# A change to a kernel

A Trainium2 kernel in raw Bass. Each change is traced through the code before it is run; then its result is given, and at the end why.

## The inputs

From the reference program:

~~~python
D_MODEL = 1024
BATCH = 1
SEQ = 256
DEPTH = 2
CHUNK = 64
N_MEM = 256
NORM_EPS = 1e-6
NEG_BIG = -1e30
GATE_CLIP = 60.0
MIX_WIDTH = D_MODEL
POOL_WIDTH = MIX_WIDTH // 2
POOL_WINDOWS = (2, 4, 8, 16)
POOL_GROUPS = len(POOL_WINDOWS)
POOL_GROUP_DIM = POOL_WIDTH // POOL_GROUPS
REC_WIDTH = MIX_WIDTH - POOL_WIDTH
REC_EXPAND = 128
REC_HEADS = REC_WIDTH // REC_EXPAND
REC_HEAD_DIM = REC_WIDTH // REC_HEADS
ATT_HEADS = 16
ATT_HEAD_DIM = MIX_WIDTH // ATT_HEADS
BAND_CHUNKS = 8
BAND = (BAND_CHUNKS + 1) * CHUNK
REL_CLIP = 256
MEM_HEADS = 4
MEM_HEAD_DIM = D_MODEL // MEM_HEADS
FF_DIM = 4 * D_MODEL
N_EVEN = (DEPTH + 1) // 2
N_ODD = DEPTH // 2
N_A_LAYERS = DEPTH // 2
N_B_LAYERS = DEPTH - N_A_LAYERS
HEAD_DIM = 64
SB_HEADS = D_MODEL // HEAD_DIM
SWA_Q_HEADS = D_MODEL // HEAD_DIM
SWA_KV_HEADS = 4
SWA_GROUP = SWA_Q_HEADS // SWA_KV_HEADS
WINDOW = 128
Q_BLOCK = 128
D_FF = 2816
ROPE_THETA = 10000.0
RMS_EPS = 1e-6
FFN_RES_SCALE = 0.5
def setup_inputs(seed=0):
    out = dict(first_inputs(seed))
    for name, value in second_inputs(seed + 1).items():
        if name != "x":
            out[name + "_2"] = value
    return out
def setup_inputs(seed=0):
    import zlib
    import numpy as np
    out = dict(_drawn_inputs(seed))
    spreads = {}
    factors = {'rec_out_gain': 2.774,
     'rel_bias': 4.163,
     'ffn1_norm_2': 8.0,
     'mix_norm_2': 8.0,
     'ffn2_norm_2': 8.0,
     'kv_norm_2': 8.0,
     'swa_sinks_2': 200.0,
     'final_norm_2': 23.749}
    for name, (base, spread) in spreads.items():
        noise = np.random.default_rng([zlib.crc32(name.encode()), seed]).standard_normal(out[name].shape)
        drawn = base * np.exp(spread * noise) if base else spread * noise
        out[name] = __import__('jax').numpy.asarray(drawn.astype(out[name].dtype))
    for name, factor in factors.items():
        out[name] = (out[name] * factor).astype(out[name].dtype)
    return out
~~~

## The kernel

This version passes the check below. Parts that the changes do not touch are left out, as marked.

~~~python
from contextlib import ExitStack
import numpy as np
import concourse.bass as bass
from concourse import mybir
P = 128
S = 256
TB = S // P
D = 1024
KT = D // P
CH = 256
RAW = 3
RING = 3
AHEAD = RING - 1
# ... lines 14 to 16 left out
REL = 256
FF = 4096
DFF = 2816
LEVELS = (64, 32, 16, 8, 4, 2, 1)
# ... lines 21 to 27 stand in the diff
TURNS_BEHIND = {4: 0, 5: 1, 6: 2, 7: 3, 8: 4, 9: 5, 11: 6, 12: 7}
CONTEXTS_BEHIND = {5: (0,), 6: (1,), 8: (2,), 9: (3,), 11: (4,), 12: (5,), 13: (6, 7)}
class Counts:
    def __init__(self, norm, rms, xn, turned, x, y, chunk, copied, hid, hid_hi, up, head, ctx, rot, front):
        self.norm, self.rms, self.xn, self.turned, self.x, self.y = norm, rms, xn, turned, x, y
        self.chunk, self.copied = chunk, copied
        self.hid, self.hid_hi, self.up, self.head, self.ctx, self.rot, self.front = hid, hid_hi, up, head, ctx, rot, front
def constants():
# ... lines 36 to 41 left out
    for m in LEVELS:
# ... lines 43 to 48 left out
        same = (i[:, None] // (2 * m)) == (i[None, :] // (2 * m))
# ... lines 50 to 87 left out
def build(nc, a, out):
# ... lines 89 to 100 left out
    with ctx:
# ... lines 102 to 106 left out
        at_h = sb("at_h", [P, KT, S], f32r)
        at_l = sb("at_l", [P, KT, S], f32r)
# ... lines 109 to 120 left out
        Y = ctx.enter_context(nc.psum_tensor("Y", [P, 4, 512], f32))
        C = ctx.enter_context(nc.psum_tensor("C", [P, 4, 512], f32))
# ... lines 123 to 128 left out
        def tiles(ap, n):
            return ap.rearrange("p (a b) -> p a b", a=n)
# ... lines 131 to 134 left out
        both = [tiles(room(4 * S), 4) for _ in range(2)]
# ... lines 136 to 147 left out
        flat = "p a b -> p (a b)"
# ... lines 149 to 184 left out
        chunk_done = sem("chunk_done")
        cols_copied = sem("cols_copied")
        up_used = sem("up_used")
        y_ready = sem("y_ready")
        squared = sem("squared")
        guessed = sem("guessed")
        x_ready = sem("x_ready")
        xn_ready = sem("xn_ready")
        xt_ready = sem("xt_ready")
        at_hi = sem("at_hi")
# ... lines 195 to 233 left out
        turned, rotated = sem("turned"), sem("rotated")
# ... lines 235 to 256 left out
        stick_cols = by_parts("sb_w_qkv_2")
        kv_cols = [("kv_w_2", None, 1, "N", "at"), ("kv_w_2", None, 0, "T", "at")]
# ... lines 259 to 272 left out
        kv_to = [wide(vt, 0), halves(kT, 0)]
# ... lines 274 to 280 left out
        net = [("norm", "at"), ("even_cols", even_cols, even_to), ("even",), ("rows", "w_out_ab", 0),
               ("meanwhile", mem_k(0) + mem_v(0), mem_k_to + v_to)]
        for l in range(2):
            if l == 1:
                net += [("meanwhile", mem_k(1)[2:], mem_k_to[2:]), ("att", "band", qkv_cols, "w_o_att"),
                        ("meanwhile", mem_v(1), v_to)]
            net += [("cols", mem_q(l), q_to), ("softmax", 4), ("rows", "w_mem_o", l)]
            net += [("meanwhile", mem_k(1)[:2], mem_k_to[:2])] if l == 0 else [("post",), ("norm", "at")]
            net += [("relu_ff", l)]
        net += [("post",), ("norm", "ahead")]
# ... lines 291 to 303 stand in the diff
            if s[0] == "norm":
                return dict(norm=1, rms=s[1] != "same", xn=2, turned=4 * (s[1] != "out"))
            if s[0] == "post":
                return dict(norm=1, rms=1, x=2)
            if s[0] == "meanwhile":
                return dict(norm=2, rms=2, x=2, xn=2, turned=4, chunk=len(s[1]), copied=len(s[1]))
            if s[0] == "add":
                return dict(x=2)
            if s[0] == "cols":
                return dict(chunk=len(s[1]), copied=len(s[1]))
            if s[0] == "even_cols":
                return dict(norm=1, rms=1, xn=2, turned=4, chunk=len(s[1]), copied=len(s[1]))
            if s[0] == "rows":
# ... lines 317 to 332 left out
        before, so_far = [], dict(norm=0, rms=0, xn=0, turned=0, x=0, y=0, chunk=0, copied=0, hid=0,
# ... lines 334 to 341 left out
        for s, at in before:
# ... lines 343 to 371 left out
        def _(sp):
# ... lines 373 to 380 left out
            for s, at in before:
# ... lines 382 to 395 left out
                elif s[0] == "relu_ff":
                    l, end = s[1], n + 2 * N_REL - 1
                    load(col("w_ff1", l, 0), n % RAW, n)
                    with nc.sync.Fori(0, (N_REL - 1) // 3) as t:
                        for j in range(3):
                            up, down = n + 1 + 2 * j, n + 2 + 2 * j
# ... lines 402 to 404 left out
                elif s[0] == "swiglu":
                    wi, wo, l, end = s[1] + "_w_in_2", s[1] + "_w_out_2", s[2], n + 3 * N_GLU - 1
# ... lines 407 to 415 left out
                elif s == ("norm", "out"):
                    for b in range(TB):
                        sp.wait_ge(xn_ready, at.xn + b + 1)
# ... lines 419 to 421 left out
        def _(pool):
# ... lines 423 to 433 left out
            for s, at in before:
# ... lines 435 to 439 left out
                if s[0] == "even_cols":
                    pool.dma_start(lb, a["rec_lb_logits"][0].partition_broadcast(P)).then_inc(lb_in, 16)
                    pool.wait_ge(chunk_done, at.chunk + 2)
                    for i in range(2):
                        pool.dma_start(pool_c[i], a["pool"][:, i * 4 * S:(i + 1) * 4 * S]).then_inc(pool_in, 16)
                    pool.wait_ge(chunk_done, at.chunk + 4)
                    for to, src in ((og, a["rec_out_gain"][0].partition_broadcast(P)),
# ... lines 447 to 449 left out
                        pool.dma_start(to, src).then_inc(even_in, 16)
                elif s[0] == "kv_cols":
                    pool.wait_ge(x_ready, at.x)
                    for to, src in ((rope[:, 0, :], a["cos"]), (rope[:, 1, :], a["sin"]), (turn_c, a["turn"]),
                                    (low_c, a["low"]), (high_c, a["high"]), (mask, a["swa"]),
                                    (sinks[:, 0:16], a["swa_sinks_2"][0].partition_broadcast(P))):
                        pool.dma_start(to, src).then_inc(swa_in, 16)
# ... lines 457 to 459 left out
                elif s[0] == "att" and s[1] == "band":
                    pool.wait_ge(x_ready, at.x)
# ... lines 462 to 464 left out
                    def load_bias(p):
# ... lines 466 to 469 left out
                        for q, keys in ((0, S), (64, 192)):
                            src = bass.AP(table.tensor, first + q, [[1, 64], [2 * REL + 1, 2], [1, keys]])
                            pool.dma_start(to[q:q + 64, :, 0:keys], src).then_inc(bias_in[p % 2], 16)
# ... lines 473 to 478 left out
                elif s[0] == "att":
                    pool.wait_ge(x_ready, at.x)
                    for to, src in ((mask[:, 0:P], a["strict"]), (suffix_c, a["suffix"]), (minus_c, a["minus"])):
                        pool.dma_start(to, src).then_inc(stick_in, 16)
                    pool.wait_ge(stick_in, 48)
                    nc.gpsimd.tensor_scalar(unseen_b[:], mask[:, 0:P], -1.0, -NEG, ALU.add, ALU.mult).then_inc(unseen_ready, 1)
# ... lines 485 to 491 left out
        def _(act):
            seq = [0]
            def again(ins):
                seq[0] += 1
                ins.then_inc(act_seq, 1)
                act.wait_ge(act_seq, seq[0])
            def exp_and_ln():
                nc.scalar.preload_act_table_set("natural_log_exp_and_others")
            def hi(n, t=None):
                if n >= N_CHUNKS:
                    return
                step = (lambda k, v: v) if t is None else (lambda k, v: t * k + v)
                act.wait_ge(loaded[n % RAW], step(6 // RAW * 16, 16 * (n // RAW + 1)))
# ... lines 505 to 514 stand in the diff
                nc.scalar.activation(stat[:, 2, j:j + 1], stat[:, 1, j:j + 1], ACT.Exp, scale=-0.5).then_inc(guessed, 1)
            def norm_guess(to, at, behind_rows=False):
                for b in range(TB):
                    if behind_rows and b == 1:
                        hi(at.chunk - 1 + AHEAD)
# ... lines 520 to 523 left out
                    else:
                        act.wait_ge(x_ready, at.x - 1 + b)
                    guess(mem_x[:, b, :] if to == "mem" else x[:, b, :], b, at)
            def norm_hi(to, at, banks, blocks=range(TB)):
                for b in blocks:
                    for h in range(2):
# ... lines 530 to 542 stand in the diff
                    act.wait_ge(kdup_ready, 1)
                    nc.scalar.activation(kdup, C[:, 2:4, :].rearrange("p a (b c) -> p (a b) c", b=2), ACT.Copy) \
                        .then_inc(kdup_copied, 1)
                if to == "out":
                    return
                if at.chunk == 0:
                    hi(0)
                norm_hi(to, at, C)
                if at.chunk == 0:
                    for n in range(1, AHEAD):
# ... lines 553 to 565 stand in the diff
                nc.scalar.activation(to[i], tiles(C[:, i % 4, :], 2), f).then_inc(cols_copied, 1)
            def part_copied(i, kind, at):
                act.wait_ge(chunk_done, at.chunk + i + 1)
                to, src, size = qkv_to[i], tiles(part_bank(i), 2), 64 ** -0.5 if PARTS[i][0] == "q" else 1.0
                if kind == "band" and PARTS[i][0] == "q":
                    to, src = backwards(to.rearrange(flat)), tiles(part_bank(i), 4)
                nc.scalar.activation(to, src, ACT.Copy, scale=size).then_inc(cols_copied, 1)
            def meanwhile(specs, to, at, behind_rows):
                then = behind_post(at)
                post(at, behind_rows)
                n = len(specs)
                for i in range(n):
                    hi(at.chunk + i + AHEAD)
                    if n > 2 and i == n - 1:
                        norm_hi("at", then, Y)
                    copied(i, specs, to, at)
                    if i == 0:
                        norm_guess("at", then)
                if n == 2:
                    norm_hi("at", then, Y)
            def cols(specs, to, at):
                for i in range(len(specs)):
                    hi(at.chunk + i + AHEAD)
                    copied(i, specs, to, at)
            def kv_cols_(to, at):
                for i in range(2):
                    hi(at.chunk + i + AHEAD)
# ... lines 593 to 599 stand in the diff
            def front_out(at):
                act.wait_ge(front_turned, at.front + 1)
                return nc.scalar.activation(hid_h[:, 0, :], C[:, 0, :], ACT.Copy)
            def relu_ff(at, same):
                n = at.chunk
                def units(j, t=None):
                    step = (lambda v: v) if t is None else (lambda v: t * 3 + v)
                    act.wait_ge(chunk_done, n + 2 * j if t is None else t * 6 + (n + 2 * j))
                    nc.scalar.activation(relu[j % 3], C[:, j % 3, :], ACT.Relu).then_inc(cols_copied, 1)
                    act.wait_ge(cols_copied, step(at.copied + j + 1))
                    nc.scalar.activation(full[j % 3], relu[j % 3], ACT.Square)
                    nc.scalar.activation(hid_h[:, j % 3, :], relu[j % 3], ACT.Square).then_inc(hid_hi, 1)
                hi(n + AHEAD)
                act.wait_ge(chunk_done, n + 1)
                nc.scalar.activation(relu[0], front_bank(same), ACT.Relu).then_inc(cols_copied, 1)
                act.wait_ge(cols_copied, at.copied + 1)
                nc.scalar.activation(full[0], relu[0], ACT.Square).then_inc(front_ready, 1)
                hi(n + 1 + AHEAD)
                front_out(at).then_inc(hid_hi, 1)
                units(1)
                hi(n + 2 + AHEAD)
                def two(j, t=None):
                    hi(n + 1 + 2 * j + AHEAD, t)
                    units(j + 1, t)
                    hi(n + 2 + 2 * j + AHEAD, t)
                with nc.scalar.Fori(0, REL_TURNS) as t:
                    for j in range(1, 4):
# ... lines 627 to 633 stand in the diff
                    step = (lambda k, v: v) if t is None else (lambda k, v: t * k + v)
                    act.wait_ge(chunk_done, step(6, n + 3 * j))
                    nc.scalar.activation(relu[j % 2], C[:, 2 * (j % 2), :], ACT.Silu).then_inc(cols_copied, 1)
                hi(n + AHEAD)
                act.wait_ge(chunk_done, n + 1)
                nc.scalar.activation(relu[0], Y[:, 0, :], ACT.Silu).then_inc(cols_copied, 1)
                hi(n + 1 + AHEAD)
                def three(j, t=None):
                    b = n + 2 + 3 * j + AHEAD
                    hi(b, t)
# ... lines 644 to 646 left out
                    hi(b + 1, t)
                    hi(b + 2, t)
                three(0)
                with nc.scalar.Fori(0, GLU_TURNS) as t:
                    for j in range(1, 3):
# ... lines 652 to 658 stand in the diff
                else:
                    act.wait_ge(probs_used, at.head + (i + 1 if kind == "mem" else 2 * i + 2))
                if kind == "mem":
                    nc.scalar.activation(at_h[:, 2 * i:2 * i + 2, :], tiles(ctx_bank(kind, i), 2), ACT.Copy).then_inc(ctx_hi, 1)
                elif kind == "band":
                    nc.scalar.activation(tiles(att_pair(0, i), 2), backwards(att_bank(i)), ACT.Copy).then_inc(ctx_hi, 1)
                elif kind == "stick":
                    nc.scalar.activation(att_pair(0, i), att_bank(i), ACT.Copy).then_inc(ctx_hi, 1)
                else:
                    nc.scalar.activation(at_h[:, i, :], ctx_bank(kind, i), ACT.Copy).then_inc(ctx_hi, 1)
            def softmax(heads, at):
                h0 = at.head
                for i in range(heads + 4):
# ... lines 672 to 680 left out
                    if 2 <= i < heads + 2:
# ... lines 682 to 685 left out
                        nc.scalar.activation(pT[k % 2], C[:, 2 + k % 2, :], ACT.Copy).then_inc(probs_copied, 1)
# ... lines 687 to 721 left out
            def att(kind, at):
# ... lines 723 to 767 left out
            def even(at):
# ... lines 769 to 784 left out
                again(nc.scalar.activation(h_stat[:, 1, :], h_stat[:, 0, :], ACT.Ln, bias=eps[:, 0:1], scale=1.0 / P))
                nc.scalar.activation(h_stat[:, 2, :], h_stat[:, 1, :], ACT.Exp, scale=-0.5).then_inc(rec_guessed, 1)
                hi(at.chunk + AHEAD)
                for b in range(TB):
                    act.wait_ge(rec_turned, b + 1)
                    nc.scalar.activation(at_h[:, 4:8, b * P:(b + 1) * P], tiles(C[:, b, :], 4), ACT.Copy).then_inc(rec_hi, 1)
                hi(at.chunk + 1 + AHEAD)
# ... lines 792 to 802 stand in the diff
                    post(at, behind)
                elif s[0] in ("cols", "q_cols"):
                    cols(s[1], s[2], at)
                elif s[0] == "kv_cols":
# ... lines 807 to 809 left out
                elif s[0] == "rows":
                    rows(at, 2 if s[1] == "w_out_ab" else 0)
                elif s[0] == "relu_ff":
                    relu_ff(at, net[i - 1][0] == "meanwhile")
                elif s[0] == "swiglu":
                    swiglu(at)
# ... lines 816 to 827 left out
        def _(dve):
            V = nc.vector
            seq = [0]
            def again(ins):
                seq[0] += 1
                ins.then_inc(dve_seq, 1)
                dve.wait_ge(dve_seq, seq[0])
            def lo(n, t=None):
                if n >= N_CHUNKS:
                    return
                dve.wait_ge(hi_split, n + 1 if t is None else t * 6 + (n + 1))
                V.tensor_tensor(w_lo[:, n % RING, :], raw[:, n % RAW, :], w_hi[:, n % RING, :].bitcast(f32),
                                ALU.subtract).then_inc(lo_split, 1)
            def newton(guess, mean, scratch):
                again(V.tensor_tensor(scratch[0], guess, guess, ALU.mult))
# ... lines 843 to 869 stand in the diff
                    for k in range(2):
                        dve.wait_ge(at_hi, at.turned + 2 * b + k + 1)
                        part = (slice(None), slice(4 * k, 4 * k + 4), slice(b * P, (b + 1) * P))
                        V.tensor_tensor(l[part], tiles(banks[:, 2 * b + k, :], 4), h[part].bitcast(f32),
                                        ALU.subtract).then_inc(at_lo, 1)
            def norm(to, at):
                norm_scale(to, at)
                if to == "out":
                    return
                if at.chunk == 0:
                    lo(0)
                norm_lo(to, at, C, [0])
                if at.chunk > 0:
                    lo(at.chunk - 1 + AHEAD)
                norm_lo(to, at, C, [1])
# ... lines 885 to 892 stand in the diff
                for b in range(TB):
                    if behind_lo and b == 1:
                        lo(at.chunk - 1 + AHEAD)
# ... lines 896 to 920 stand in the diff
                post(at, True)
                for i in range(n):
                    lo(at.chunk + i + AHEAD)
                    if i == 0:
                        norm_scale("at", then)
                    if i == n - 1:
                        norm_lo("at", then, Y)
            def add(factor, at, blocks=range(TB)):
                for b in blocks:
                    if b == 0:
                        dve.wait_ge(y_ready, at.y)
                    else:
                        dve.wait_ge(chunk_done, at.chunk)
                    V.scalar_tensor_tensor(x[:, b, :], Y[:, 2 * b:2 * b + 2, :].rearrange(flat), factor, x[:, b, :],
                                           ALU.mult, ALU.add).then_inc(x_ready, 1)
# ... lines 936 to 941 left out
            def relu_ff(at):
                n = at.chunk
                def units(j, t=None):
                    dve.wait_ge(hid_hi, at.hid_hi + j + 1 if t is None else t * 3 + (at.hid_hi + j + 1))
# ... lines 946 to 961 left out
            def swiglu(at):
                n = at.chunk
                def units(j, t=None):
                    step = (lambda k, v: v) if t is None else (lambda k, v: t * k + v)
                    dve.wait_ge(chunk_done, step(6, n + 3 * j + 1))
                    dve.wait_ge(cols_copied, step(2, at.copied + j + 1))
# ... lines 968 to 975 left out
                dve.wait_ge(chunk_done, n + 2)
                dve.wait_ge(cols_copied, at.copied + 1)
# ... lines 978 to 992 left out
            def contexts(i, at, kind):
                dve.wait_ge(ctx_hi, at.ctx + i + 1)
                if kind == "mem":
                    V.tensor_tensor(at_l[:, 2 * i:2 * i + 2, :], tiles(ctx_bank(kind, i), 2),
                                    at_h[:, 2 * i:2 * i + 2, :].bitcast(f32), ALU.subtract).then_inc(ctx_lo, 1)
# ... lines 998 to 1027 left out
            def maxima(kind, p, at, bank):
# ... lines 1029 to 1047 left out
                if kind == "swa":
# ... lines 1049 to 1051 left out
                    V.tensor_tensor(tiles(a_stat[:, 3, four], 2), m, sink[0], ALU.add).then_inc(scores_max, 2)
# ... lines 1053 to 1081 left out
            def keeps(p):
                for h in (2 * p, 2 * p + 1):
# ... lines 1084 to 1086 left out
                    V.scalar_tensor_tensor(pair_pr[p % 3][:, h % 2, :], stick_bank(h)[:, 0:SEEN], 0.0, band_sc[h % 4],
                                           ALU.max, ALU.add).then_inc(keep_ready, 1)
            def att(kind, at):
# ... lines 1090 to 1108 left out
            def rope_(t, c, done, bank=None):
                turned_to = Y[:, c if bank is None else bank, :]
                cos, sin = (rope[:, i:i + 1, :].broadcast_to([P, 2, S]) for i in range(2))
                dve.wait_ge(turned, done + c + 1)
# ... lines 1113 to 1116 left out
                V.tensor_tensor(halves(t, c), tiles(rot[0], 2), tiles(rot[1], 2), ALU.add).then_inc(rotated, 1)
# ... lines 1118 to 1133 left out
            def even_cols_(n, at):
                f = f_t.rearrange(flat)
                by_block = lambda t: t[:, None, :].broadcast_to([P, TB, 512])
                for i in range(n):
# ... lines 1138 to 1146 left out
                    elif i == 3:
                        dve.wait_ge(cols_copied, at.copied + 4)
# ... lines 1149 to 1167 left out
                    elif i == 8:
                        dve.wait_ge(gates_ln, 1)
                        dve.wait_ge(keys_shared, 1)
                        V.tensor_tensor(f, soft_f, xn[:, 0, :], ALU.add).then_inc(decays_ready, 1)
            def even(at):
# ... lines 1173 to 1210 left out
                for b in range(TB):
                    r = h_stat[:, 6, 4 * b:4 * b + 4][:, :, None].broadcast_to([P, 4, P])
                    again(V.tensor_tensor(tiles(xn[:, b, 0:512], 4), tiles(C[:, 2 + b, :], 4), r, ALU.mult))
                    V.tensor_tensor(xn[:, b, 0:512], xn[:, b, 0:512], g_t[:, b, :], ALU.mult).then_inc(rec_normed, 1)
                lo(at.chunk + AHEAD)
                for b in range(TB):
                    dve.wait_ge(rec_hi, b + 1)
                    part = (slice(None), slice(4, 8), slice(b * P, (b + 1) * P))
                    V.tensor_tensor(at_l[part], tiles(C[:, b, :], 4), at_h[part].bitcast(f32), ALU.subtract).then_inc(rec_lo, 1)
                lo(at.chunk + 1 + AHEAD)
            for i, (s, at) in enumerate(before):
                if s == ("norm", "same"):
                    rope_keys(at)
                elif s == ("norm", "ahead"):
                    (last, last_at) = before[i - 1]
# ... lines 1226 to 1232 stand in the diff
                    norm(s[1], at)
                elif s[0] == "post":
                    post(at)
                elif s[0] == "add":
                    add(s[1], at)
# ... lines 1238 to 1241 left out
                elif s[0] == "kv_cols":
# ... lines 1243 to 1257 left out
                elif s[0] == "att":
                    att(s[1], at)
                elif s[0] == "even":
                    even(at)
        @block.tensor
        def _(pe):
# ... lines 1264 to 1270 stand in the diff
                    if j == 1:
                        split_ready(n)
                    elif j == 0:
                        pe.wait_ge(hi_split, n + 1)
                    for k in range(KT):
                        if j != 1 and k % 4 == 0:
# ... lines 1277 to 1288 stand in the diff
                for b in range(TB):
                    for k in range(2):
                        last = nc.tensor.transpose(C[:, 0, k * S + b * P:k * S + (b + 1) * P],
                                                   full[0][:, b * S + k * P:b * S + (k + 1) * P], ident[:])
                last.then_inc(front_turned, 1)
            def col_chunk(n, kind, h, l, bank, t=None, split=None, some=range(2)):
                split_ready(n, t)
                if split is not None:
                    pe.wait_ge(at_lo, split + 1)
                wh, wl = (w[:, n % RING, :].rearrange("p (k c) -> p k c", k=KT) for w in (w_hi, w_lo))
                for i in some:
                    part = slice(i * P, (i + 1) * P)
                    to = bank[:, i * S:(i + 1) * S]
                    if kind == "T":
                        passes = [((wh[:, k, part], h[:, k, :]), (wh[:, k, part], l[:, k, :]), (wl[:, k, part], h[:, k, :]))
                                  for k in range(KT)]
                    else:
                        passes = [((h[:, k, part], wh[:, k, :]), (h[:, k, part], wl[:, k, :]), (l[:, k, part], wh[:, k, :]))
# ... lines 1307 to 1310 left out
                    for step, (k, j) in enumerate(order):
                        if split is not None and step % 4 == 0 and (kind == "N" or i == 0) and step // KT != 1:
                            pe.wait_ge(at_hi if step < KT else at_lo, split + (2 * i if kind == "N" else 2) + k // 4 + 1)
                        last = mm(to, *passes[k][j], start=step == 0, stop=step == 3 * KT - 1)
                if 1 in some:
                    last.then_inc(chunk_done, 1)
            def row_chunk(n, h, l, first, end, t=None, blocks=range(TB)):
                split_ready(n, t)
                wh, wl = (w[:, n % RING, :].rearrange("p (k c) -> p k c", k=2) for w in (w_hi, w_lo))
                for b in blocks:
                    for k in range(2):
                        part = slice(b * P, (b + 1) * P)
                        for still, moving, j in ((h[k], wh, 0), (h[k], wl, 1), (l[k], wh, 2)):
                            for half in range(2):
                                last = mm(Y[:, 2 * b + half, :], still[:, part], moving[:, k, half * 512:(half + 1) * 512],
                                          start=first and k == 0 and j == 0, stop=end and k == 1 and j == 2)
                    if b == 1:
                        last.then_inc(chunk_done, 1)
                    elif end:
                        last.then_inc(y_ready, 1)
            def cols(specs, at, some=None):
                for i in range(len(specs)) if some is None else some:
                    kind, src = specs[i][3:]
                    if i >= 4:
                        pe.wait_ge(cols_copied, at.copied + i - 3)
                    h, l = (mem_h, mem_l) if src == "mem" else (at_h, at_l)
                    col_chunk(at.chunk + i, kind, h, l, C[:, i % 4, :], split=at.turned - 4 if src == "at" and i == 0 else None)
            def meanwhile(specs, at, blocks):
                n = len(specs) if len(specs) == 2 else len(specs) - 1
                pe.wait_ge(cols_copied, at.copied)
                cols(specs, at, range(n))
                then = behind_post(at)
                norm(then, Y, blocks=blocks)
                cols(specs, at, range(n, len(specs)))
            def rows(at, some, of=None):
# ... lines 1346 to 1357 left out
            def turn_block(b, ready, banks):
                pe.wait_ge(xn_ready, ready)
# ... lines 1360 to 1364 left out
            def norm(at, banks, doubled=False, warm=False, blocks=range(TB)):
                for b in blocks:
                    if doubled and b == 1:
                        pe.wait_ge(kdup_copied, 1)
                    elif warm and b == 1:
                        stay_warm(WARM_BLOCK)
                    turn_block(b, at.xn + b + 1, banks)
            def stay_warm(n):
                for _ in range(n):
                    mm(C[:, 3, :], zeros[:, 0:P], zeros[:], start=True, stop=True)
            def hidden(slot):
                return [[t[:, slot, k * S:(k + 1) * S] for k in range(2)] for t in (hid_h, hid_l)]
            def relu_ff(at, same):
# ... lines 1378 to 1386 stand in the diff
                col_chunk(n + 1, "T", at_h, at_l, C[:, 1, :], some=[0])
                front_turn(at)
                col_chunk(n + 1, "T", at_h, at_l, C[:, 1, :], some=[1])
                down(0)
                with nc.tensor.Fori(0, REL_TURNS) as t:
                    for j in range(1, 4):
                        up(j + 1, t)
# ... lines 1394 to 1418 stand in the diff
                front_turn(at)
                col_chunk(n + 3, "T", h, l, C[:, 3, :])
                if at.rot > 0:
                    pe.wait_ge(rotated, at.rot)
                down(0)
                with nc.tensor.Fori(0, GLU_TURNS) as t:
                    for j in range(1, 3):
                        gate_up(j + 1, t)
# ... lines 1427 to 1434 stand in the diff
                h0 = at.head
                pe.wait_ge(cols_copied, at.copied)
                for i in range(heads + 3):
                    if i < heads:
# ... lines 1439 to 1487 left out
            def pairs(at):
                h0 = at.head
                pe.wait_ge(cols_copied, at.copied)
# ... lines 1491 to 1527 left out
            def att(kind, specs, at):
# ... lines 1529 to 1535 left out
                for j in range(14):
                    if j < 12:
                        if j >= 2:
                            pe.wait_ge(cols_copied, c0 + j - 1)
# ... lines 1540 to 1543 left out
                    else:
                        if j == 12:
                            pe.wait_ge(cols_copied, c0 + 12)
                            pe.wait_ge(ctx_lo, at.ctx + 5)
                        att_rows(j - 12)
                    for p in CONTEXTS_BEHIND.get(j, ()):
                        pe.wait_ge(cols_copied, c0 + PARTS.index(f"v{p // 2}") + 1)
                        pe.wait_ge(weights_ready if kind == "stick" else probs_copied, (0 if kind == "stick" else at.head) + 2 * p + 2)
                        if p in (5, 6):
                            pe.wait_ge(weights_ready if kind == "stick" else scores_scaled, 14 if kind == "stick" else at.head + 16)
# ... lines 1554 to 1556 left out
                    if j in SCORES_BEHIND:
                        p = SCORES_BEHIND[j]
                        pe.wait_ge(cols_copied, c0 + PARTS.index(f"k{p // 2}") + 1)
# ... lines 1560 to 1565 left out
                    if j in TURNS_BEHIND:
                        if kind == "stick":
# ... lines 1568 to 1573 left out
            def rope_(t, c, bank):
                mm(Y[:, bank, :], turn_c, halves(t, c), start=True, stop=True).then_inc(turned, 1)
            def rope_keys(at):
                pe.wait_ge(cols_copied, at.copied)
                pe.wait_ge(swa_in, 16 * 7)
# ... lines 1579 to 1585 stand in the diff
            def q_cols_(specs, at):
                n = len(specs)
                for i in range(n + 1):
                    if i < n:
                        cols(specs, at, [i])
                    if i >= 1:
                        pe.wait_ge(cols_copied, at.copied + i)
# ... lines 1593 to 1599 left out
            def even_cols_(specs, at):
                for i in range(len(specs)):
# ... lines 1602 to 1604 left out
                    elif i == 6:
                        pe.wait_ge(at_lo, at.turned + 4)
                        pe.wait_ge(pool_in, 32)
                        pe.wait_ge(cols_copied, at.copied + 6)
# ... lines 1609 to 1626 left out
            def even(at):
                pe.wait_ge(decays_ready, 1)
                pe.wait_ge(keys_copied, 1)
                for l in range(2 + len(LEVELS)):
# ... lines 1631 to 1642 left out
                    if l == 0:
                        pe.wait_ge(cols_copied, at.copied)
# ... lines 1645 to 1669 left out
                rows(at, range(2))
# ... lines 1671 to 1676 left out
            pe.wait_ge(ident_in, 16)
            pe.wait_ge(setup, 1)
            for (s, at), last, after in zip(before, [None] + net, net[1:] + [None]):
                if s[0] == "norm" and s[1] not in ("out", "same"):
# ... lines 1681 to 1687 stand in the diff
                        double(at)
                    blockwise = after[0] in ("relu_ff", "swiglu", "kv_cols", "att")
                    norm(at, C, len(s) > 2, s[1] == "at" and not blockwise, range(1 if blockwise else TB))
                elif s[0] == "meanwhile":
                    meanwhile(s[1], at, range(1 if after[0] == "relu_ff" else TB))
                elif s[0] == "cols":
                    cols(s[1], at)
                elif s[0] == "rows":
                    if s[1] == "w_out_ab":
                        rows(at, range(2, 4))
                    else:
                        rows(at, range(4), "mem" if s[1] == "w_mem_o" else "pair")
# ... lines 1700 to 1733 left out
~~~

## The check

Each version is built for the chip and then run in the instruction-level simulator with its race detector on. The run must end, and the outputs must be finite and agree with the reference within bounds. A version can fail by a data race, a semaphore race, a deadlock, NaN or inf, wrong values, a read of memory that it has not written, or a refusal by the build. The simulator fills memory that was never written with NaN and refuses most reads of bytes that still belong to an earlier tile.

## Change 1, to the kernel above

~~~diff
--- before.py
+++ after.py
@@ -21,7 +21,7 @@
 POOL_WINDOWS = (2, 4, 8, 16)
 GATE_CLIP = 60.0
 N_NORMS = 24
-WARM_START, WARM_POST, WARM_ADD, WARM_BLOCK = 20, 21, 8, 3
+WARM_START, WARM_POST, WARM_ADD, WARM_AHEAD, WARM_BLOCK = 20, 21, 8, 12, 3
 PAIRS = 8
 PARTS = ("v0", "q0", "k0", "q1", "k1", "q2", "k2", "v1", "q3", "k3", "v2", "v3")
 SCORES_BEHIND = {3: 0, 4: 1, 5: 2, 6: 3, 7: 4, 8: 5, 10: 6, 11: 7}
@@ -291,13 +291,13 @@
         for l in range(2):
             net += [("swiglu", "ffn1", l), ("add", 0.5)]
             if l == 0:
-                net += [("norm", "at"), ("att", "stick", stick_cols, "sb_w_o_2")]
+                net += [("norm", "ahead"), ("att", "stick", stick_cols, "sb_w_o_2")]
             else:
                 net += [("norm", "at", "double"), ("q_cols", q_cols, q_to), ("pairs",),
                         ("rows", "swa_w_o_2", 0)]
             net += [("add", 1.0), ("norm", "ahead"), ("swiglu", "ffn2", l), ("add", 0.5)]
             if l == 0:
-                net += [("norm", "at"), ("kv_cols", kv_cols, kv_to), ("norm", "same")]
+                net += [("norm", "ahead"), ("kv_cols", kv_cols, kv_to), ("norm", "same")]
         net += [("norm", "out")]
         N_REL, N_GLU = FF // CH, DFF // CH
         def counts(s):
@@ -505,10 +505,10 @@
                 if n >= RING:
                     act.wait_ge(chunk_done, step(6, n - RING + 1))
                 nc.scalar.activation(w_hi[:, n % RING, :], raw[:, n % RAW, :], ACT.Copy).then_inc(hi_split, 1)
-            def guess(src, b, at):
+            def guess(src, b, at, shift=0):
                 j = 2 * at.rms + b
                 nc.scalar.activation(xn[:, b, :], src, ACT.Square, accum_out=stat[:, 0, j:j + 1]).then_inc(squared, 1)
-                act.wait_ge(squared, j + 1)
+                act.wait_ge(squared, j + 1 + shift)
                 ln = nc.scalar.activation(stat[:, 1, j:j + 1], stat[:, 0, j:j + 1], ACT.Ln, bias=eps[:, 1:2], scale=4.0 / D)
                 nc.scalar.activation(stat[:, 3, j:j + 1], stat[:, 0, j:j + 1], ACT.Identity, bias=eps[:, 2:3], scale=-4.0 / D)
                 again(ln)
@@ -530,13 +530,29 @@
                         act.wait_ge(xt_ready, at.turned + 2 * b + h + 1)
                         nc.scalar.activation((mem_h if to == "mem" else at_h)[:, 4 * h:4 * h + 4, b * P:(b + 1) * P],
                                              tiles(banks[:, 2 * b + h, :], 4), ACT.Copy).then_inc(at_hi, 1)
-            def norm_ahead(at, behind_rows):
-                for b in range(TB):
-                    act.wait_ge(x_ready, at.x - 1 + b)
-                    guess(x[:, b, :], b, at)
-                    if behind_rows and b == 0:
-                        hi(at.chunk - 1 + AHEAD)
-                    norm_hi("at", at, C, [b])
+            def x_guess(b, at, shift=0):
+                act.wait_ge(x_ready, at.x - 1 + b)
+                guess(x[:, b, :], b, at, shift)
+            def y_guess(b, at, shift=0):
+                if b == 0:
+                    act.wait_ge(y_ready, at.y)
+                else:
+                    act.wait_ge(chunk_done, at.chunk)
+                guess(Y[:, 2 * b:2 * b + 2, :], b, at, shift)
+            def add_ahead(then):
+                x_guess(0, then)
+                hi(then.chunk - 1 + AHEAD)
+                norm_hi("at", then, C, [0])
+                x_guess(1, then)
+                norm_hi("at", then, C, [1])
+            def post_ahead(at, then):
+                y_guess(0, at)
+                hi(then.chunk - 1 + AHEAD)
+                x_guess(0, then, -1)
+                y_guess(1, at, 1)
+                norm_hi("at", then, C, [0])
+                x_guess(1, then)
+                norm_hi("at", then, C, [1])
             def norm(to, at, double, behind_rows):
                 norm_guess(to, at, behind_rows)
                 if double:
@@ -553,13 +569,9 @@
                         hi(n)
             def post(at, behind_rows):
                 for b in range(TB):
-                    if b == 0:
-                        act.wait_ge(y_ready, at.y)
-                    else:
-                        if behind_rows:
-                            hi(at.chunk - 1 + AHEAD)
-                        act.wait_ge(chunk_done, at.chunk)
-                    guess(Y[:, 2 * b:2 * b + 2, :], b, at)
+                    if behind_rows and b == 1:
+                        hi(at.chunk - 1 + AHEAD)
+                    y_guess(b, at)
             def copied(i, specs, to, at):
                 act.wait_ge(chunk_done, at.chunk + i + 1)
                 f = ACT.Silu if specs is even_cols and i < 2 else ACT.Copy
@@ -593,7 +605,7 @@
                     if i == 1:
                         norm_hi("mem", at, C)
                     act.wait_ge(chunk_done, at.chunk + i + 1)
-                    nc.scalar.activation(to[i], tiles(Y[:, 2 + i, :], 2), ACT.Copy).then_inc(cols_copied, 1)
+                    nc.scalar.activation(to[i], tiles(Y[:, 3 * i, :], 2), ACT.Copy).then_inc(cols_copied, 1)
             def rows(at, first):
                 for i in range(first, 3):
                     hi(at.chunk + i + AHEAD)
@@ -627,7 +639,6 @@
                         two(j, t)
                 for j in range(1 + 3 * REL_TURNS, N_REL - 1):
                     two(j)
-                hi(n + 2 * N_REL - 1 + AHEAD)
             def swiglu(at):
                 n = at.chunk
                 def gate(j, t=None):
@@ -652,7 +663,6 @@
                         three(j, t)
                 for j in range(1 + 2 * GLU_TURNS, N_GLU - 1):
                     three(j)
-                hi(n + 3 * N_GLU - 1 + AHEAD)
             def contexts(i, at, kind):
                 if kind == "stick":
                     act.wait_ge(weights_used, 2 * i + 2)
@@ -792,11 +802,13 @@
             act.wait_ge(setup, 1)
             exp_and_ln()
             for i, (s, at) in enumerate(before):
-                behind = net[i - 2 if net[i - 1][0] == "add" else i - 1][0] in ("rows", "att")
-                if s == ("norm", "same"):
+                behind = net[i - 2 if net[i - 1][0] == "add" else i - 1][0] in ("rows", "att", "relu_ff", "swiglu")
+                if s == ("norm", "same") or s[0] == "post" and net[i + 1] == ("norm", "ahead"):
                     continue
+                elif s == ("norm", "ahead") and net[i - 1][0] == "post":
+                    post_ahead(before[i - 1][1], at)
                 elif s == ("norm", "ahead"):
-                    norm_ahead(at, behind)
+                    add_ahead(at)
                 elif s[0] == "norm":
                     norm(s[1], at, len(s) > 2, behind)
                 elif s[0] == "post":
@@ -843,27 +855,27 @@
                 again(V.tensor_tensor(scratch[0], scratch[0], mean, ALU.mult))
                 again(V.tensor_scalar(scratch[1], scratch[0], -0.5, 1.5, ALU.mult, ALU.add))
                 again(V.tensor_tensor(scratch[2], guess, scratch[1], ALU.mult))
-            def rms(b, at):
+            def rms(b, at, shift):
                 j = 2 * at.rms + b
                 guess, v4, part, r = (stat[:, k, j:j + 1] for k in (2, 3, 4, 6))
-                dve.wait_ge(guessed, j + 1)
+                dve.wait_ge(guessed, j + 1 + shift)
                 again(V.scalar_tensor_tensor(part, guess, v4, guess, ALU.mult, ALU.mult))
                 again(V.scalar_tensor_tensor(r, part, 3.0, guess, ALU.add, ALU.mult))
-            def scaled(src, b, at, same=False):
+            def scaled(src, b, at, same=False, shift=0):
                 j = 2 * at.rms + b
                 if same:
                     j -= 2
                 else:
-                    rms(b, at)
+                    rms(b, at, shift)
                 if at.norm == 0:
                     dve.wait_ge(first_gain_in, 16)
                 else:
                     dve.wait_ge(gains_in[at.norm % 2], 16 * ((at.norm + 1) // 2))
                 return V.scalar_tensor_tensor(xn[:, b, :], src, stat[:, 6, j:j + 1], gain[:, at.norm % 2, :], ALU.mult, ALU.mult)
-            def norm_scale(to, at, blocks=range(TB)):
+            def norm_scale(to, at, blocks=range(TB), shift=0):
                 for b in blocks:
                     src = mem_x[:, b, :] if to == "mem" else x[:, b, :]
-                    scaled(src, b, at, to == "same").then_inc(xn_ready, 1)
+                    scaled(src, b, at, to == "same", shift).then_inc(xn_ready, 1)
             def norm_lo(to, at, banks, blocks=range(TB)):
                 h, l = (mem_h, mem_l) if to == "mem" else (at_h, at_l)
                 for b in blocks:
@@ -885,8 +897,8 @@
                 if at.chunk == 0:
                     for n in range(1, AHEAD):
                         lo(n)
-            def post_scale(b, at):
-                again(scaled(Y[:, 2 * b:2 * b + 2, :].rearrange(flat), b, at))
+            def post_scale(b, at, shift=0):
+                again(scaled(Y[:, 2 * b:2 * b + 2, :].rearrange(flat), b, at, shift=shift))
             def post_add(b):
                 V.tensor_tensor(x[:, b, :], x[:, b, :], xn[:, b, :], ALU.add).then_inc(x_ready, 1)
             def post(at, behind_lo=False):
@@ -896,25 +908,22 @@
                     post_scale(b, at)
                     post_add(b)
             def post_ahead(at, then):
-                lo(then.chunk - 1 + AHEAD)
                 post_scale(0, at)
                 post_add(0)
-                post_scale(1, at)
-                norm_scale("at", then, [0])
+                lo(then.chunk - 1 + AHEAD)
+                norm_scale("at", then, [0], -1)
+                post_scale(1, at, 1)
+                norm_lo("at", then, C, [0])
                 post_add(1)
-                norm_lo("at", then, C, [0])
                 norm_scale("at", then, [1])
                 norm_lo("at", then, C, [1])
-            def add_ahead(factor, at, then, behind_rows):
+            def add_ahead(factor, at, then):
                 add(factor, at, [0])
-                if not behind_rows:
-                    lo(then.chunk - 1 + AHEAD)
                 norm_scale("at", then, [0])
                 add(factor, at, [1])
                 norm_lo("at", then, C, [0])
-                if behind_rows:
-                    lo(then.chunk - 1 + AHEAD)
                 norm_scale("at", then, [1])
+                lo(then.chunk - 1 + AHEAD)
                 norm_lo("at", then, C, [1])
             def meanwhile(n, at):
                 then = behind_post(at)
@@ -1226,7 +1235,7 @@
                     if last[0] == "post":
                         post_ahead(last_at, at)
                     else:
-                        add_ahead(last[1], last_at, at, net[i - 2][0] in ("rows", "att"))
+                        add_ahead(last[1], last_at, at)
                 elif s[0] in ("post", "add") and net[i + 1] == ("norm", "ahead"):
                     continue
                 elif s[0] == "norm":
@@ -1264,7 +1273,7 @@
             mm = nc.tensor.matmul
             def split_ready(n, t=None):
                 pe.wait_ge(lo_split, n + 1 if t is None else t * 6 + (n + 1))
-            def front_part(n, h, l, b, to, split, passes=range(3)):
+            def front_part(n, h, l, b, to, split, passes=(0, 2, 1)):
                 wh, wl = (w[:, n % RING, :].rearrange("p (k c) -> p k c", k=KT) for w in (w_hi, w_lo))
                 part = slice(b * P, (b + 1) * P)
                 for j in passes:
@@ -1277,12 +1286,12 @@
                             pe.wait_ge(at_hi if j == 0 else at_lo, split + 2 * b + k // 4 + 1)
                         still, moving = ((h, wh), (h, wl), (l, wh))[j]
                         last = mm(to[:, b * S:(b + 1) * S], still[:, k, part], moving[:, k, :],
-                                  start=j == 0 and k == 0, stop=j == 2 and k == KT - 1)
+                                  start=j == 0 and k == 0, stop=j == 1 and k == KT - 1)
                 return last
             def front_one(n, to, at, banks):
-                front_part(n, at_h, at_l, 0, to, at.turned - 4, range(2))
+                front_part(n, at_h, at_l, 0, to, at.turned - 4, (0, 2))
                 turn_block(1, at.xn, banks)
-                front_part(n, at_h, at_l, 0, to, at.turned - 4, [2])
+                front_part(n, at_h, at_l, 0, to, at.turned - 4, (1,))
                 front_part(n, at_h, at_l, 1, to, at.turned - 4).then_inc(chunk_done, 1)
             def front_turn(at):
                 pe.wait_ge(front_ready, at.front + 1)
@@ -1378,9 +1387,10 @@
                 n = at.chunk
                 def up(j, t=None):
                     col_chunk(n + 2 * j - 1, "T", at_h, at_l, C[:, j % 3, :], t)
-                def down(j, t=None, end=False):
+                def down(j, t=None, blocks=range(TB)):
                     pe.wait_ge(hid_lo, at.hid + j + 1 if t is None else t * 3 + (at.hid + j + 1))
-                    row_chunk(n + 2 * N_REL - 1 if end else n + 2 * j + 2, *hidden(j % 3), t is None and j == 0, end, t)
+                    end = j == N_REL - 1
+                    row_chunk(n + 2 * N_REL - 1 if end else n + 2 * j + 2, *hidden(j % 3), t is None and j == 0, end, t, blocks)
                 if same:
                     pe.wait_ge(cols_copied, at.copied)
                 front_one(n, front_bank(same), at, Y if same else C)
@@ -1394,25 +1404,31 @@
                         down(j, t)
                 for j in range(1 + 3 * REL_TURNS, N_REL - 1):
                     up(j + 1)
-                    down(j)
-                down(N_REL - 1, end=True)
+                    if j < N_REL - 2:
+                        down(j)
+                for b in range(TB):
+                    for j in (N_REL - 2, N_REL - 1):
+                        down(j, None, [b])
             def swiglu(at, same):
                 n = at.chunk
                 h, l = (mem_h, mem_l) if same else (at_h, at_l)
                 def gate_up(j, t=None):
                     col_chunk(n + 3 * j - 1, "T", h, l, C[:, 2 * (j % 2), :], t)
                     col_chunk(n + 3 * j, "T", h, l, C[:, 2 * (j % 2) + 1, :], t)
-                def down(j, t=None, end=False):
+                def down(j, t=None, blocks=range(TB)):
                     pe.wait_ge(hid_lo, at.hid + j + 1 if t is None else t * 2 + (at.hid + j + 1))
-                    row_chunk(n + 3 * N_GLU - 1 if end else n + 3 * j + 4, *hidden(j % 2), t is None and j == 0, end, t)
+                    end = j == N_GLU - 1
+                    row_chunk(n + 3 * N_GLU - 1 if end else n + 3 * j + 4, *hidden(j % 2), t is None and j == 0, end, t, blocks)
                 split = at.turned - 4
+                if same:
+                    pe.wait_ge(cols_copied, at.copied - 1)
                 front_part(n, h, l, 0, Y[:, 0, :], split)
                 if same:
                     rope_keys(at)
-                front_part(n + 1, h, l, 0, Y[:, 1, :], split, range(2))
+                front_part(n + 1, h, l, 0, Y[:, 1, :], split, (0, 2))
                 if not same:
                     turn_block(1, at.xn, C)
-                front_part(n + 1, h, l, 0, Y[:, 1, :], split, [2])
+                front_part(n + 1, h, l, 0, Y[:, 1, :], split, (1,))
                 front_part(n, h, l, 1, Y[:, 0, :], split).then_inc(chunk_done, 1)
                 front_part(n + 1, h, l, 1, Y[:, 1, :], split).then_inc(chunk_done, 1)
                 col_chunk(n + 2, "T", h, l, C[:, 2, :])
@@ -1427,8 +1443,11 @@
                         down(j, t)
                 for j in range(1 + 2 * GLU_TURNS, N_GLU - 1):
                     gate_up(j + 1)
-                    down(j)
-                down(N_GLU - 1, end=True)
+                    if j < N_GLU - 2:
+                        down(j)
+                for b in range(TB):
+                    for j in (N_GLU - 2, N_GLU - 1):
+                        down(j, None, [b])
             def half_of(t, h):
                 return t[64 * (h % 2):64 * (h % 2) + 64, h // 2, :]
             def softmax(heads, at):
@@ -1579,7 +1598,7 @@
                 rope_(kT, 0, 2)
             def kv_cols_(at):
                 n = at.chunk
-                front_one(n, Y[:, 2, :], at, C)
+                front_one(n, Y[:, 0, :], at, C)
                 col_chunk(n + 1, "T", at_h, at_l, Y[:, 3, :], some=[0])
                 norm(at, C)
                 col_chunk(n + 1, "T", at_h, at_l, Y[:, 3, :], some=[1])
@@ -1681,7 +1700,7 @@
                     if last is None:
                         stay_warm(WARM_START)
                     elif last[0] == "post":
-                        stay_warm(WARM_POST)
+                        stay_warm(WARM_AHEAD if s[1] == "ahead" else WARM_POST)
                     elif last[0] == "add" and s[1] == "at":
                         stay_warm(WARM_ADD)
                     if len(s) > 2:
~~~

### Trace

1. The diff, in order:
   - Adds a warm-up constant.
   - Turns two `("norm", "at")` into `"ahead"`, before the stick attention and before `kv_cols`.
   - `guess` gains `shift` on `squared`; ACT gains `x_guess`, `y_guess`, `add_ahead` and `post_ahead`.
   - ACT `post` is regrouped. The K/V copy source moves from `Y[:, 2 + i]` to `Y[:, 3 * i]`.
   - The last `hi` of `relu_ff` and `swiglu` goes, and `behind` now names both.
   - DVE gets `shift` on `guessed` and reordered ahead paths.
   - PE `front_part` runs passes (0, 2, 1).
   - The last two `down` chunks run block by block.
   - `swiglu(same)` gains a wait on `cols_copied`. `kv_cols_` writes `Y[:, 0]`. The warm counts change.

2. Shifted counts. Let R = 2 * at.rms of the post, so the next norm starts at R+2.
   - ACT squares in the order post 0, norm 0, post 1, norm 1, so `squared` goes R+1..R+4.
   - The waits are R+1; (R+2)+1-1 = R+2; (R+1)+1+1 = R+3; (R+3)+1 = R+4.
   - DVE waits on `guessed` in the same order with shifts 0, -1, 1, 0, giving the same four values. `stat` columns stay indexed by j. All match.

3. Are `xn` and `x` safe in `post_ahead`?
   - ACT `x_guess(0, then)` writes `xn[0]` after `x_ready >= then.x - 1`, the increment of `post_add(0)`, which read `xn[0]`.
   - DVE `norm_scale(..., [0], -1)` reads `x[0]`, written earlier on DVE. Its wait on `guessed` R+2 follows ACT's wait on that `x_ready`, so the read-after-write passes through a semaphore.
   - `post_scale(1, at, 1)` uses `again`, so `post_add(1)` sees finished `xn[1]`. `x_guess(1)` waits for `then.x`. Closed.

4. Can `post_ahead` block?
   - ACT: y0, hi, x0, y1, norm_hi 0, x1, norm_hi 1.
   - DVE: scale 0, add 0, lo, norm 0, scale 1, norm_lo 0, add 1, norm 1, norm_lo 1.
   - ACT x0 needs add 0, DVE lo needs hi, and norm_lo 0 needs norm_hi 0, which ACT issues before x1. norm_hi 0 needs PE's turn, which needs xn 0.
   - The `hi` needs `chunk_done >= then.chunk - 1`, which PE reaches with no help from the post. No cycle.

5. `add_ahead`: ACT is x0, hi, norm_hi 0, x1, norm_hi 1. DVE is add 0, norm 0, add 1, norm_lo 0, norm 1, lo, norm_lo 1. PE's second front chunk in `swiglu` needs `hi_split` n+2 before `turn_block(1)`, which ACT gives before norm_hi 0. Its pass 1 needs that `lo` only after `turn_block(1)`, and DVE issues norm 1 before `lo`. No cycle.

6. Is the removed `hi` replaced at every successor? It was chunk n+2*16-1+2, which is `then.chunk - 1 + AHEAD`.
   - relu_ff 0 goes to `meanwhile`: `post` with `behind` true issues it.
   - relu_ff 1 goes to post plus ahead: issued in `post_ahead`.
   - swiglu to add to ahead: in `add_ahead`.
   - swiglu to add to norm at double: `norm_guess` at b == 1.
   - swiglu to norm out: n >= N_CHUNKS returns.
   - Stick `att` and `rows` before ahead: also `add_ahead`. Each issues it once.

7. Last `down` chunks, relu: N_REL = 16. The tail runs up to j = 14, where only `up(15)`, chunk n+29, is issued.
   - ACT `units(15)` waits n+30, met by `up(15)` without `down(14)`.
   - Then b = 0 uses chunks n+30 and n+31, and `y_ready` comes at end. With b = 1, chunk n+30 then n+31 each increment `chunk_done`, in order.
   - Split n+31 needs `chunk_done` n+29, which `down(13)`, chunk n+28, gives. hi(n+32) needs n+30. Slots 2 and 0 of three are live.

8. Swiglu: N_GLU = 11. `gate_up(10)` is chunks n+29 and n+30. `units(10)` waits n+31, already met. hi(n+33) needs n+31, met too. `down(9)` and `down(10)` are n+31 and n+32, in slots 1 and 0; slot 0 was last read by `down(8)`, chunk n+28. REL_TURNS and GLU_TURNS are not printed. The prints start the remainder at 1+3T and 1+2T; a loop that already held j = 14 or 9 would, in whole turns, run on to `up(16)` or `gate_up(11)`, which do not exist, so the loop cannot already contain that `down`. Accumulation into Y starts only in `down(0)`, and the order of adds does not reset any `has_written` bits.

9. Pass order (0, 2, 1). j = 0 waits `hi_split`, j = 2 waits `at_lo`, and j = 1 waits `split_ready`. Start is at j = 0, k = 0 and stop at j = 1, k = 7. `front_one` now asks for `at_lo` of block 0 before `turn_block(1)`. DVE always issues block 0's `norm_lo` before block 1's: in `norm`, in both ahead paths and, with n = 2 in front of `relu_ff`, in `meanwhile`. ACT's norm_hi also starts with block 0. No wait is circular.

10. `kv_cols` banks. Add of block 1 reads `Y[:, 2:4]` while PE starts the first chunk, so bank 2 would have collided. The code now writes `Y[:, 0]`, read only by add 0, which precedes xn 0. `Y[:, 3]` is written after `turn_block(1)`, hence after add 1. The copy reads banks 0 and 3, as written.

11. Next, `swiglu(same)` writes `Y[:, 0]`. The copy of chunk 0 reads it, and the new `cols_copied >= at.copied - 1` is exactly that copy; `front_part`'s `at_hi` wait, on a `norm_hi` that ACT issues after this copy, covers it too. `rope_keys` writes bank 2 and waits for both. `Y[:, 1]` has no late reader.

12. In the post case, PE starts writing Y bank 0 for the next swiglu while DVE may read banks 2 and 3 for block 1. Banks 0 and 1 were read by y0 and scale 0, both before xn 0. The Trainium skill's PSUM page makes a collision one of bank and quadrant, so different banks are clean.

13. Stick attention: `part_bank` and the opening of PE `att` are left out. Only a first chunk in `Y[:, 2]` or `Y[:, 3]` would race with add 1. `col_chunk` with `split` waits for just one `at_lo` before writing, which protects turn bank 0. That fits a first destination in bank 0, but does not prove it. Later parts follow `turn_block(1)`.

14. Warm-up matmuls write `C[:, 3, :]` before `turn_block(0)`. relu_ff uses C 0 to 2, and the turned bank 3 of the earlier norm was read before `at_lo`. The pool's gain reload waits are left out; the post's gain is now read after the next norm's first scale, while both slots are live, and post 1 still precedes `x_ready` of block 1.

15. Weighed: no fault is found in the printed lines. The riskiest new access is the front chunk written while block 1 of Y is being read. It is closed for `kv_cols` by `front_one(n, Y[:, 0, :], ...)` and for swiglu by banks 0 and 1. The unseen stick bank leaves a possible race. The forecast is a pass.

Verdict before the run: it passes the check (chance of passing: 80 in 100).

### Result

The version passed the check.

## Why change 1 passed

A near version failed with a data race:

~~~text
PsumBankConflict: PSUM bank conflict (core 0): PE WRITE(Y) and the earlier DVE READ(Y) both use PSUM bank 2, partitions 0-31, and nothing orders them: the earlier instruction is DVE instruction #717 and engine PE is only synchronized with DVE instructions through #716.
[cut]
~~~

From that version to this one:

~~~diff
--- before.py
+++ after.py
@@ -606,5 +606,5 @@
                         norm_hi("mem", at, C)
                     act.wait_ge(chunk_done, at.chunk + i + 1)
-                    nc.scalar.activation(to[i], tiles(Y[:, 2 + i, :], 2), ACT.Copy).then_inc(cols_copied, 1)
+                    nc.scalar.activation(to[i], tiles(Y[:, 3 * i, :], 2), ACT.Copy).then_inc(cols_copied, 1)
             def rows(at, first):
                 for i in range(first, 3):
@@ -1421,4 +1421,6 @@
                     row_chunk(n + 3 * N_GLU - 1 if end else n + 3 * j + 4, *hidden(j % 2), t is None and j == 0, end, t, blocks)
                 split = at.turned - 4
+                if same:
+                    pe.wait_ge(cols_copied, at.copied - 1)
                 front_part(n, h, l, 0, Y[:, 0, :], split)
                 if same:
@@ -1597,5 +1599,5 @@
             def kv_cols_(at):
                 n = at.chunk
-                front_one(n, Y[:, 2, :], at, C)
+                front_one(n, Y[:, 0, :], at, C)
                 col_chunk(n + 1, "T", at_h, at_l, Y[:, 3, :], some=[0])
                 norm(at, C)
~~~

The riskiest place is the start of `kv_cols`, now that `("norm", "ahead")` precedes it. `add_ahead` issues `add(factor, at, [0])`, `norm_scale("at", then, [0])`, then `add(factor, at, [1])`. PE may therefore turn block 0 and start the front chunk while DVE still reads `Y[:, 2:4]`.

In the near version `front_one(n, Y[:, 2, :], at, C)` wrote that bank. The message has PE's write and DVE's read on bank 2, with PE synchronized through #716 only. #717 is likely the block 1 add and #716 the first `norm_scale`. Before the change, both adds preceded the first `xn_ready`, which protected bank 2.

Now `front_one(n, Y[:, 0, :], at, C)` writes a bank that only the block 0 add read, before `xn_ready` of block 0. `Y[:, 3, :]` follows `turn_block(1, at.xn, banks)`, which waits for the scale issued after the block 1 add.

The move puts the K/V copy of chunk 0 on the bank that `swiglu` writes first. `pe.wait_ge(cols_copied, at.copied - 1)` orders that, as `front_part`'s wait on `at_hi` does too; its omission alone was not run. The deciding rule, two engines on one bank and quadrant need an order, is in the message and the Trainium skill's PSUM page.

On a chip. No chip run of this version is shown, and a pass in the simulator leaves that open.

The trace in hindsight. The forecast was right. Step 10 decided it: it names bank 2 as the collision and bank 0 as read only by the block 0 add; step 11 closes the reuse by `swiglu`. Recounted: `squared` R+1 to R+4, removed `hi` at n+33 in `relu_ff` (in `swiglu`, n+34, which step 6 does not write out), relu tail chunks n+30 and n+31, swiglu tail n+31 and n+32, all agree. Step 8 inferred the loop bounds from unprinted `REL_TURNS` and `GLU_TURNS`, step 13 left the stick bank open, and step 14 left the gain reload waits open. The pass settles these doubts for the simulator only.

To carry over. When a norm's first block is released before the second block's add, check that each early PSUM write on PE avoids the banks that add still reads. If a chunk moves to another bank, check its copy out against the next writer of that bank.
